# A change to a kernel

A Trainium2 kernel in Tile. Each change is traced through the code before it is run; then its result is given, and at the end why.

## The inputs

From the reference program:

~~~python
D_MODEL = 1024
BATCH = 1
SEQ = 1024
DEPTH = 2
GLA_HEADS = 4
GLA_DK = 32
GLA_DV = 64
GLA_RANK = 16
GLA_GATE_TEMP = 16.0
DIFF_HEADS = 4
DIFF_HD = 64
DIFF_DV = 2 * DIFF_HD
HGRN_HEADS = 4
HGRN_DK = 64
HGRN_DV = 64
CHUNK = 16
Q_BLOCK = 128
ROPE_THETA = 10000.0
EPS = 1e-6
F_FLOOR = 1e-30
GLA_W = GLA_HEADS * GLA_DV
DIFF_W = DIFF_HEADS * DIFF_DV
HGRN_W = HGRN_HEADS * HGRN_DV
MIX_W = GLA_W + DIFF_W + HGRN_W
IN_SIZES = (
    GLA_HEADS * GLA_DK, GLA_HEADS * GLA_DK, GLA_W, GLA_W, GLA_RANK, GLA_RANK,
    DIFF_HEADS * 2 * DIFF_HD, DIFF_HEADS * 2 * DIFF_HD, DIFF_W, DIFF_W,
    HGRN_HEADS * HGRN_DK, HGRN_HEADS * HGRN_DK, HGRN_HEADS * HGRN_DK, HGRN_W, HGRN_W,
)
IN_W = sum(IN_SIZES)
DEPTH_2 = 1
CHUNK_2 = 64
PLE_DIM = 256
D_MIX = D_MODEL
D_CONV = D_MIX // 2
D_LRU = D_MIX - D_CONV
CONV_HEADS = 8
LRU_HEADS = 8
LRU_HEAD_DIM = D_LRU // LRU_HEADS
CONV_WIDTH = 31
LRU_CONV_WIDTH = 4
LRU_C = 8.0
N_GROUPS = 4
EXPERTS_PER_GROUP = 8
TOP_K = 2
def setup_inputs(seed=0):
    out = dict(first_inputs(seed))
    for name, value in second_inputs(seed + 1).items():
        if name != "x":
            out[name + "_2"] = value
    return out
def setup_inputs(seed=0):
    import zlib
    import numpy as np
    out = dict(_drawn_inputs(seed))
    spreads = {}
    factors = {'conv_dw_b_2': 3.787,
     'conv_ln_g_2': 3.069,
     'conv_ln_b_2': 5.168,
     'lru_b_r_2': 46.23,
     'lru_b_i_2': 29.845,
     'b_group_2': 5.073,
     'b_expert_2': 5.536,
     'g_ple_2': 8.0,
     'g_ple_proj_2': 3.886}
    for name, (base, spread) in spreads.items():
        noise = np.random.default_rng([zlib.crc32(name.encode()), seed]).standard_normal(out[name].shape)
        drawn = base * np.exp(spread * noise) if base else spread * noise
        out[name] = __import__('jax').numpy.asarray(drawn.astype(out[name].dtype))
    for name, factor in factors.items():
        out[name] = (out[name] * factor).astype(out[name].dtype)
    return out
~~~

## The kernel

This version passes the check below. Parts that the changes do not touch are left out, as marked.

~~~python
import math
from contextlib import ExitStack, contextmanager, nullcontext
import numpy as np
import concourse.bass as bass
import concourse.tile as tile
from concourse import mybir
from concourse.bass import ds
from concourse._compat import with_exitstack
F32 = mybir.dt.float32
F32R = mybir.dt.float32r
I32 = mybir.dt.int32
BF16 = mybir.dt.bfloat16
U32 = mybir.dt.uint32
AF = mybir.ActivationFunctionType
OP = mybir.AluOpType
AX = mybir.AxisListType
PSUM = bass.MemoryType.PSUM
DRAM = bass.MemoryType.DRAM
S = 1024
D = 1024
EPS = 1e-6
DEPTH = 2
NE = 32
# ... lines 24 to 32 stand in the diff
NB = 2 * S // 128 + NE
ORDER = [q for d in range(DBL) for q in [d] + list(range(DBL + (NE - DBL) * d // DBL, DBL + (NE - DBL) * (d + 1) // DBL))]
def _chunks():
    r = np.arange
    gq, gk, gv, gg, ga, dq, dk, dv, dg, hq, zf, zb, hi, hg = (
        0, 128, 256, 512, 768, 800, 1312, 1824, 2336, 2848, 3104, 3360, 3616, 3872)
    def z(h):
        return np.concatenate([r(zf + 64 * h, zf + 64 * h + 64), r(zb + 64 * h, zb + 64 * h + 64)])
    c = [
        ("g0", r(gg, gg + 256)),
        ("g6", r(hg, hg + 256)),
        ("g2", r(dg, dg + 256)),
        ("g4", r(dg + 256, dg + 512)),
        ("z0", np.concatenate([z(0), z(1)])),
        ("hq", r(hq, hq + 256)),
        ("hi", r(hi, hi + 256)),
        ("z2", np.concatenate([z(2), z(3)])),
        ("gx", r(gq, gq + 256)),
        ("ga", r(ga, ga + 32)),
        ("gv", r(gv, gv + 256)),
        ("dq0", r(dq, dq + 256)),
# ... lines 54 to 68 left out
def _constants():
    cols = []
    def add(name, a):
        a = np.asarray(a, np.float32).reshape(128, -1)
        CONST[name] = (sum(x.shape[1] for x in cols), a.shape[1])
        cols.append(a)
    i = np.arange(128)
    s, t = i[:, None], i[None, :]
    add("ident", np.eye(128))
    add("ones", np.ones((128, 128)))
# ... lines 79 to 86 left out
    one = np.ones((128, 16))
# ... lines 88 to 102 left out
def _vectors(I):
    cols = []
    def add(name, a):
        a = np.asarray(a).reshape(128, -1)
        VEC[name] = (sum(x.shape[1] for x in cols), a.shape[1])
        cols.append(a)
    dup = lambda a: np.concatenate([a, a], 0)
    for l in range(DEPTH):
        bf, bb = I["gla_ba_fwd"][l].reshape(2, 64), I["gla_ba_bwd"][l].reshape(2, 64)
        add(f"ba{l}", np.concatenate([bf, bb], 1).T)
        add(f"lb{l}", dup(I["hgrn_lb_logits"][l].reshape(4, 64).T))
# ... lines 114 to 116 left out
    ch = lambda a: a.reshape(4, 128).T
# ... lines 118 to 132 left out
def pack(I):
# ... lines 134 to 139 left out
    a["wp"] = np.stack([np.concatenate([_kt(I["w_in"][l][:, c]).reshape(-1) for _, c in CHUNKS])
# ... lines 141 to 170 left out
def r32(ap):
    return ap.bitcast(F32)
# ... lines 173 to 175 left out
def kernel_body(ctx: ExitStack, tc: tile.TileContext, A: dict, out: bass.AP, upto=99, dbg=None):
    nc = tc.nc
    V, G, SC, T, SY = nc.vector, nc.gpsimd, nc.scalar, nc.tensor, nc.sync
# ... lines 179 to 185 left out
    cpf = front.enter_context(tc.tile_pool(name="cpf", bufs=1))
    dr = ctx.enter_context(tc.tile_pool(name="dr", bufs=1, space=DRAM))
    SC.preload_act_table_set("natural_log_exp_and_others")
    ident_t = cp.tile([128, 128], F32, name="ident")
# ... lines 190 to 192 left out
    def C(name, n=None):
        o, w = CONST[name]
        return cst[:, o - 128:o - 128 + w]
# ... lines 196 to 198 left out
    ident = ident_t
    epsb = cp.tile([128, 1], F32, name="epsb")
    V.memset(epsb, EPS)
# ... lines 202 to 206 left out
    nlam = cpf.tile([128, 2], F32, name="nlam")
    wdn = cpf.tile([128, 2], F32, name="wdn")
    xd = dr.tile([S, D], F32, name="xd")
    sgd = dr.tile([8, 128, S], F32, name="sgd")
    yd = dr.tile([128, 8, S], F32, name="yd")
# ... lines 212 to 223 left out
    ANY = (AF.Copy, AF.Identity, AF.Square, AF.Abs)
    in_set = {}
    @contextmanager
    def act_set(name, first=False):
        bb = nc.cur_bb.bb
        edge = lambda: mybir.DependencyInfo(mybir.DependencyClass.NoSync, mybir.DependencyReason.DATA)
        ins = SC.preload_act_table_set(name)
        if first:
            tc.keep_in_program_order(ins)
        else:
            for prev in in_set.pop(0):
                tc.add_manual_dep(ins.ins, prev, edge(), reason="act_set")
# ... lines 236 to 238 left out
        for i in users:
            tc.add_manual_dep(i, ins.ins.name, edge(), reason="act_set")
        in_set[0] = [i.name for i in users] + [ins.ins.name]
# ... lines 242 to 244 left out
        SY.dma_start(t, bass.AP(tensor=a.tensor, offset=a.offset + row * D, ap=[[0, 128], [1, D]]))
        return t
    def rstd_of(pool, ss, n, tag):
        v = pool.tile([128, 1], F32, tag=tag, name="rv")
        SC.activation(v, ss, AF.Ln, bias=epsb, scale=1.0 / n)
        SC.activation(v, v, AF.Exp, scale=-0.5)
        return v
    def norm_T(pool, ps, x, wb, i, keep=None, at=None):
        ss = pool.tile([128, 1], F32, tag="ss", name="ss")
        jk = keep if keep is not None else pool.tile([128, D], F32, tag="xn", name="jk")
        SC.activation(jk, x, AF.Square, accum_out=ss)
# ... lines 256 to 261 left out
    def split_T(ps, src, th, tl, i, n):
        for g in range(0, n, 4):
            p = ps.tile([128, 4, 128], F32, tag="mm", name="pT")
            for j in range(4):
                T.transpose(p[:, j, :], src[:, (g + j) * 128:(g + j + 1) * 128], ident)
# ... lines 267 to 269 left out
    def load_w(pool, src, k, w, eng=None, tag="w", parts=2, spool=None, stag="ws"):
        wh = pool.tile([128, k, w], F32R, tag=tag + "h", name="wh")
        wl = pool.tile([128, k, w], F32R, tag=tag + "l", name="wl")
        n = k // parts
        for i in range(parts):
            t = slice(i * n, (i + 1) * n)
            s_ = (spool or pool).tile([128, n, w], F32, tag=stag, name="ws")
# ... lines 277 to 280 left out
    def load_full(pool, spool, src):
        wh = pool.tile([128, 8, D], F32R, tag="fh", name="wfh", bufs=1)
        wl = pool.tile([128, 8, D], F32R, tag="fl", name="wfl", bufs=1)
        for cc in range(4):
            for i in range(2):
                sl = (slice(None), slice(i * 4, i * 4 + 4), slice(cc * 256, cc * 256 + 256))
                s_ = spool.tile([128, 4, 256], F32, tag="ws", name="ws")
# ... lines 288 to 292 left out
        T.matmul(ps, ah, bh, start=first, stop=False)
        T.matmul(ps, ah, bl, start=False, stop=False)
        T.matmul(ps, al, bh, start=False, stop=last)
    def feat(ps_pool, w, c0, m, half):
        wh, wl = w
# ... lines 298 to 302 left out
    def tokm(ps_pool, w, n, i, c0=0, at=None, tag="acc"):
        wh, wl = w
# ... lines 305 to 313 left out
        SC.activation(b, b, AF.Exp, scale=-1.0)
        SC.activation(b, b, AF.Ln, bias=1.0)
        SC.activation(b, b, AF.Exp, scale=-1.0)
# ... lines 317 to 319 left out
        V.tensor_tensor(b, b, x, op=OP.mult)
# ... lines 321 to 329 left out
    def banks(n):
        b = stack()
        return [b] + [b.enter_context(tc.tile_pool(name=f"{t}{n}", bufs=k, space=PSUM))
                      for t, k in (("pa", 3), ("pm", 3), ("po", 2))]
    wst = stack()
    wp = wst.enter_context(tc.tile_pool(name="w0", bufs=2))
    bk, pa, pm, po = banks(0)
    with tc.tile_pool(name="p0", bufs=2) as p0:
# ... lines 338 to 353 left out
    V.tensor_scalar(dl, dl, 1.0, None, op0=OP.add)
# ... lines 355 to 360 left out
    def scan_prep(sw, l, lg, Q, K, hgrn, fi, Qi, dst, j):
# ... lines 362 to 367 left out
            V.tensor_tensor_scan(c[:, t], C("ones"), lg[:, t], 0.0, op0=OP.mult, op1=OP.add)
        sm = sw.tile([128, 32], F32, tag="sm", name="sm")
# ... lines 370 to 405 left out
        SC.activation(e, d, AF.Exp, scale=sc)
        SC.activation(d, d, AF.Exp, scale=-sc)
# ... lines 408 to 412 left out
        X = lambda k: bc(ex[:, k, :nb, None], [128, nb, bl])
# ... lines 414 to 421 left out
    def scan_intra(sw, ps, o, hgrn, v, hv, j):
# ... lines 423 to 432 left out
        for hh in range(1 if hgrn else 2):
# ... lines 434 to 436 left out
            pf = ps.tile([128, 4, 128], F32, tag="mm", name="pf")
# ... lines 438 to 469 left out
    def finish(pool, ps, f, half, oT, sq, onesm, dstf, tag="mm", eng=V):
        t = slice(half * 512, half * 512 + 512)
        sg = pool.tile([128, 512], F32, tag="sg", name="sg", bufs=1)
        SY.dma_start(sg, sgd[f][:, t])
        G.tensor_tensor(oT, oT, sg, op=OP.mult)
        p = ps.tile([128, 512], F32, tag=tag, name="pN")
        T.matmul(p, onesm, sq, start=True, stop=True)
        SC.activation(sq, p, AF.Ln, bias=epsb)
        SC.activation(sq, sq, AF.Exp, scale=-0.5)
        eng.tensor_tensor(oT, oT, sq, op=OP.mult)
# ... lines 480 to 498 left out
    def general_scans(l):
        fl = nc.values_load(flagi[0:1, l:l + 1], min_val=0, max_val=1, skip_runtime_bounds_check_because="0 or 1")
        st = ExitStack()
        wp = st.enter_context(tc.tile_pool(name=f"xw{l}", bufs=1))
# ... lines 503 to 506 left out
        with tc.If(fl > 0):
# ... lines 508 to 518 left out
            for n in range(6):
# ... lines 520 to 551 left out
                ones = C("ones")[:, 0:2] if hgrn else C("hone")
                with tc.For_i(0, 64) as dv:
# ... lines 554 to 563 left out
                    s_ = t_("s")
# ... lines 565 to 574 left out
            for f in (0, 1, 6, 7):
                for j in range(2):
                    t = slice(j * 512, j * 512 + 512)
                    oT, sq = t_("v", (128, 512)), t_("z", (128, 512))
                    for hh in range(2):
                        src = osd[4 + f, :, hh, t] if f < 2 else osd[2 * (f - 6) + hh, :, 0, t]
                        SY.dma_start(oT[hh * 64:hh * 64 + 64], src)
                    SC.activation(sq, oT, AF.Square)
                    finish(gp, pm, f, j, oT, sq, C("b64"), lambda y, t: SY.dma_start(yd[:, f, t], y))
        st.close()
    def small_constants():
        lam = VC("lam")
        SC.activation(sp[:, 0], lam, AF.Abs)
        SC.activation(sp[:, 0], sp[:, 0], AF.Exp, scale=-1.0)
        SC.activation(sp[:, 0], sp[:, 0], AF.Ln, bias=1.0)
# ... lines 590 to 594 left out
        with tc.tile_pool(name="lq", bufs=1) as lqp:
# ... lines 596 to 599 left out
            for l in range(DEPTH):
                li = 0.8 - 0.6 * math.exp(-0.3 * l)
                for i in range(2):
                    V.scalar_tensor_tensor(lt_, lqs[:, l, 2 * i], 1.0, lqs[:, l, 2 * i + 1],
                                           op0=OP.mult, op1=OP.mult, accum_out=la[:, i:i + 1])
                SC.activation(la, la, AF.Exp)
                V.tensor_sub(nlam[:, l:l + 1], la[:, 1:2], la[:, 0:1])
                V.tensor_scalar(nlam[:, l:l + 1], nlam[:, l:l + 1], -li, None, op0=OP.add)
                V.tensor_scalar(wdn[:, l:l + 1], VC(f"dn{l}"), 1.0 - li, None, op0=OP.mult)
    for l in range(DEPTH):
        p1 = stack()
        st = p1.enter_context(tc.tile_pool(name=f"st{l}", bufs=2))
        sv = p1.enter_context(tc.tile_pool(name=f"sv{l}", bufs=1))
        sw = p1.enter_context(tc.tile_pool(name=f"sw{l}", bufs=1))
        def gates(f0):
            w = load_w(wp, wsrc(l, f"g{f0}"), 8, 256)
            wn = VC(f"gn{l}") if f0 == 0 else VC(f"hn{l}") if f0 == 6 else wdn[:, l:l + 1]
            for ff in range(2):
                for half in range(2):
                    p = feat(pa, w, ff * 128, 128, half)
                    g = sigm(st, p, [128, 512])
                    V.scalar_tensor_tensor(g, p, wn, g, op0=OP.mult, op1=OP.mult)
                    SY.dma_start(sgd[f0 + ff][:, half * 512:half * 512 + 512], g)
        def spill_q(p, n, half, scale):
            g = st.tile([128, 512], F32, tag="q", name="g")
            SC.activation(g, p, AF.Copy, scale=scale)
# ... lines 626 to 637 left out
        def hgrn_gate(h, zc, j):
            pz = sw.tile([128, 512], F32, tag="tmp", bufs=4, name="pz")
            SC.activation(pz, zc, AF.Exp, scale=-1.0, accum_out=far[:, 2, h * 2 + j:h * 2 + j + 1])
            SC.activation(zc, pz, AF.Ln, bias=1.0)
            SC.activation(zc, zc, AF.Exp, scale=-1.0)
            V.scalar_tensor_tensor(pz, pz, oml[:, l, h:h + 1], zc, op0=OP.mult, op1=OP.mult)
            lg = sw.tile([128, 512], F32, tag="tmp", bufs=4, name="lg")
            SC.activation(lg, zc, AF.Ln, bias=lbs[:, l, h:h + 1], scale=oml[:, l, h:h + 1])
            return lg, pz
        def scan_out(hgrn, f, parts, v, hvs):
            for half in range(2):
                oT = sw.tile([128, 512], F32, tag="oT", name="oT", bufs=1)
                sq = sw.tile([128, 512], F32, tag="sq", name="sq", bufs=1)
                p = po.tile([128, 4, 128], F32, tag="o", name="pO")
                for c in range(4):
                    n = half * 4 + c
                    if hgrn:
                        for hh, (As, s_, qi) in enumerate(parts):
                            q0 = hh * 64
                            T.matmul(p[q0:q0 + 64, c, :], v[:, n, hvs[hh]:hvs[hh] + 64], As[half][0][:, c, :],
                                     start=True, stop=False)
                            T.matmul(p[q0:q0 + 64, c, :], s_[:, n, :], qi[:, n * 128:(n + 1) * 128],
                                     start=False, stop=True)
                    else:
                        As, s_, qi = parts[0]
                        for hh in range(2):
                            q0 = hh * 64
                            T.matmul(p[q0:q0 + 64, c, :], v[:, n, hvs[hh]:hvs[hh] + 64], As[half][hh][:, c, :],
                                     start=True, stop=False)
                        T.matmul(p[:, c, :], s_[:, n, :], qi[:, n * 128:(n + 1) * 128], start=False, stop=True)
                pf = p.rearrange("p c t -> p (c t)")
                SC.activation(oT, pf, AF.Copy)
                SC.activation(sq, pf, AF.Square)
                finish(sw, pm, f, half, oT, sq, C("b64"), lambda y, t: SY.dma_start(yd[:, f, t], y))
        hiv = sv.tile([128, 8, 256], F32, tag="vv", name="hiv")
        def hgrn_pair(hp, zs):
            with tc.high_priority(AHEAD):
                Sp = sw.tile([128, 2, 8, 64], F32, tag="S", name="S")
                lgk = {}
                for hh in range(2):
                    h = 2 * hp + hh
                    qi = sw.tile([128, S], F32, tag="Qi", name="Qi", bufs=2)
                    g8 = sw.tile([128, 8], F32, tag="g8", name="g8", bufs=2)
                    U = sw.tile([128, 8, 64], F32, tag="U", name="U", bufs=1)
                    As = []
                    for j in range(2):
                        t = slice(j * 512, j * 512 + 512)
                        lg, kk = hgrn_gate(h, zs[hh * 2 + j], j)
                        Q = load_dup(h // 2, (h % 2) * 64, j, "Q")
                        o = scan_prep(sw, l, lg, Q, kk, True, h * 2 + j, qi[:, t], {"g": g8}, j)
                        a, pU = scan_intra(sw, pm, o, True, hiv, h * 64, j)
                        SC.activation(U[:, j * 4:j * 4 + 4, :], pU, AF.Copy)
                        As.append(a)
                    lgk[hh] = (As, scan_states(Sp[:, hh], U, g8), qi)
# ... lines 692 to 699 left out
        for i in range(8):
            p = tokm(pa, wi, 256, i)
            SC.activation(hiv[:, i, :], p[:, :256], AF.Copy)
# ... lines 703 to 716 left out
        for half in range(2):
            t = slice(half * 512, half * 512 + 512)
            p = feat(pa, wg, 0, 32, half)
            SC.activation(gaT[:, t], p[:32], AF.Copy)
        wv = load_w(wp, wsrc(l, "gv"), 8, 256)
        gvv = sv.tile([128, 8, 256], F32, tag="vv", name="gvv")
        for i in range(8):
            p = tokm(pa, wv, 256, i)
            SC.activation(gvv[:, i, :], p[:, :256], AF.Copy)
        with tc.high_priority(AHEAD):
            for tt in range(2):
                qi = sw.tile([128, S], F32, tag="Qi", name="Qi", bufs=2)
                g8 = sw.tile([128, 8], F32, tag="g8", name="g8", bufs=2)
                U = sw.tile([128, 8, 128], F32, tag="U", name="U", bufs=1)
                As = []
                for j in range(2):
                    t = slice(j * 512, j * 512 + 512)
                    p = pm.tile([128, 512], F32, tag="mm", name="pu")
                    T.matmul(p, wa_sb[:, l, tt, :], gaT[:, t], start=True, stop=True)
# ... lines 736 to 738 left out
                    SC.activation(au, p, AF.Abs, bias=ba)
                    V.tensor_scalar(mu, p, ba, 0.0, op0=OP.add, op1=OP.min)
                    SC.activation(au, au, AF.Exp, scale=-1.0)
                    SC.activation(au, au, AF.Ln, bias=1.0)
                    lg = sw.tile([128, 512], F32, tag="tmp", bufs=4, name="lg")
                    V.tensor_sub(lg, mu, au)
                    Q, K = load_dup(2, tt * 64, j, "Q"), load_dup(3, tt * 64, j, "K32")
                    o = scan_prep(sw, l, lg, Q, K, False, 8 + tt * 2 + j, qi[:, t], {"g": g8}, j)
                    a, pU = scan_intra(sw, pm, o, False, gvv, tt * 128, j)
                    for hh in range(2):
                        V.tensor_scalar(U[:, j * 4:j * 4 + 4, hh * 64:hh * 64 + 64], pU[:, :, hh * 64:hh * 64 + 64],
                                        C("hone")[:, hh:hh + 1], None, op0=OP.mult)
                    As.append(a)
                Sg = sw.tile([128, 8, 128], F32, tag="S", name="S")
                s_ = scan_states(Sg, U, g8)
                scan_out(False, tt, [(As, s_, qi)], gvv, [tt * 128, tt * 128 + 64])
# ... lines 755 to 758 left out
        def place(at, shape, dt, **kw):
            if at[1] in ("st", "sh"):
                kw["bufs"] = 2
            return at[0].tile(shape, dt, tag=at[1], name="pl", **kw)
        def rope(n, hp, i, w, acc, tr, at, eng=G):
# ... lines 764 to 771 left out
            eng.tensor_tensor(t1[:, 0::2], t1[:, 0::2], t2[:, 1::2], op=OP.subtract)
            eng.tensor_tensor(t1[:, 1::2], t1[:, 1::2], t2[:, 0::2], op=OP.add)
# ... lines 774 to 776 left out
            for hh in range(2):
                for ii in range(2):
                    T.transpose(pT[:, hh, ii * 128:ii * 128 + 128],
                                asm[0][:, ii, hh * 4:hh * 4 + 4].rearrange("p b d -> p (b d)"), ident)
            h = place(at[2], [128, 2, 256], F32)
            rope.last = SC.activation(h, pT, AF.Copy, scale=0.125 if n == 0 else 1.0)
# ... lines 783 to 785 left out
        def values(hp, i, w, acc, at):
            p = tokm(acc[0], w, 256, i, tag=acc[1])
            h = place(at[2], [128, 256], F32)
            SC.activation(h, p[:, :256], AF.Copy)
            SY.dma_start(dvd[2 * hp:2 * hp + 2, :, i * 128:i * 128 + 128].rearrange("h p c -> p h c"),
                         h.rearrange("p (h c) -> p h c", h=2))
        at1 = ((st, "q"), (st, "t2r"), (st, "sgb"))
        for n, nm in enumerate(("dq", "dk")):
            w = load_w(wp, wsrc(l, f"{nm}0"), 8, 256)
            for i in range(8):
                rope(n, 0, i, w, (pa, "acc"), (pa, "acc"), at1)
        w = load_w(wp, wsrc(l, "dv0"), 8, 256)
        for i in range(8):
            values(0, i, w, (pa, "acc"), at1)
        wq1 = load_w(wp, wsrc(l, "dq1"), 8, 256)
        if l == 0 and "sgd" in dbg:
            SY.dma_start(dbg["sgd"], sgd)
        p1.close()
        bk.close()
        general_scans(l)
        if upto < 2:
            return
        hst = stack()
        hp_ = hst.enter_context(tc.tile_pool(name=f"ah{l}", bufs=1))
        p2 = stack()
        aw = p2.enter_context(tc.tile_pool(name=f"aw{l}", bufs=2))
# ... lines 812 to 817 stand in the diff
            else:
                a = 2 if h == 2 else 6
                Q, K, v = r32(ATh[:, a:a + 2]), r32(ATl[:, a]), r32(ATl[:, a + 1])
            if h == 0:
                Q = Q.rearrange("p (c k) t -> p c (k t)", c=2)
                v = v.rearrange("p k t -> p (k t)")
            else:
                K = K.rearrange("p (c t) -> p c t", c=2)
            loads = []
            for d_ in range(2):
                rows = slice(d_ * 64, d_ * 64 + 64)
                loads.append(lambda rows=rows: SY.dma_start(Q[rows], qd[h]))
# ... lines 830 to 896 stand in the diff
            def step(n, i):
                if n not in got:
                    got[n] = load_w(wp, wsrc(l, ("dq1", "dk1", "dv1")[n]), 8, 256)
                if n < 2:
                    rope(n, 1, i, got[n], (tp, "t"), (tp, "t"), at2, V if n == 0 and i < 4 else G)
                else:
                    values(1, i, got[n], (tp, "t"), at2)
                if i == 2 and n < 2:
                    with tc.issue_after(rope.last.ins):
                        got[n + 1] = load_w(wp, wsrc(l, ("dq1", "dk1", "dv1")[n + 1]), 8, 256)
            return [lambda n=n, i=i: step(n, i) for n in range(3) for i in range(8)]
        wo = {}
        def wo_load(cc):
            tags = {2: ("QS", "KH"), 3: ("KL", "v")}.get(cc, ("wh", "wl"))
            wh, wl = ((wp if cc < 2 else hp_).tile([128, 8, 256], F32R, tag=t, name="wo") for t in tags)
            wo[cc] = (wh, wl)
# ... lines 913 to 922 stand in the diff
        def next_loads(h):
            l_ = ops[h + 1]["loads"] if h + 1 in ops else []
            return [l_.pop(0) for _ in range(min(PER, len(l_)))]
        ops = {0: head_prep(0)}
# ... lines 927 to 933 stand in the diff
            else:
# ... lines 935 to 950 stand in the diff
        p3 = stack()
        yp = p3.enter_context(tc.tile_pool(name=f"oy{l}", bufs=1))
        xp = p3.enter_context(tc.tile_pool(name=f"ox{l}", bufs=2))
        bk, pa, pm, po = banks(l + 1)
        wpost = row_bc(yp, 2 + l, "wpost")
        wnext = row_bc(yp, 1 if l == 0 else 4, "wnext")
        def projected(i):
            r0 = slice(i * 128, (i + 1) * 128)
            jk = xp.tile([128, 512], mybir.dt.bfloat16, tag="jk", name="jk", bufs=1)
            ss = xp.tile([128, 2], F32, tag="ss2", name="ss")
            for j, t in enumerate(("st", "sh")):
                ym = hp_.tile([128, 4, 128], F32, tag=t, name="ym", bufs=2)
                f = slice(4 * j, 4 * j + 4)
                SY.dma_start(ym, yd[:, f, r0])
                SC.activation(ATh[:, f, r0], ym, AF.Copy)
                V.tensor_tensor(ATl[:, f, r0], ym, r32(ATh[:, f, r0]), op=OP.subtract)
            ps = []
            for c in range(2):
                p = po.tile([128, 512], F32, tag="o", name="pK") if c else pa.tile([128, 512], F32, tag="acc", name="pK")
                for n in range(2):
                    wh, wl = wo[2 * c + n]
                    for k in range(8):
                        mm3(p[:, n * 256:n * 256 + 256], ATh[:, k, r0], ATl[:, k, r0], wh[:, k, :], wl[:, k, :],
                            k == 0, k == 7)
                SC.activation(jk, p, AF.Square, accum_out=ss[:, c:c + 1])
                ps.append(p)
            return i, ss, ps
        def normed(i, ss, ps):
            r0 = slice(i * 128, (i + 1) * 128)
# ... lines 980 to 987 left out
            G.tensor_tensor(x, x, y, op=OP.add)
# ... lines 989 to 992 left out
        late = projected(0)
        for i in range(8):
            now = projected(i + 1) if i < 7 else None
            normed(*late)
            late = now
# ... lines 998 to 1001 left out
    def half(j):
        return slice(j * 512, j * 512 + 512)
# ... lines 1004 to 1008 left out
    bt = bst.enter_context(tc.tile_pool(name="bt", bufs=1))
# ... lines 1010 to 1022 left out
    def conv_tile(f):
        w = load_w(wp, A["w2in"][f], 8, 256, G)
        u = shifted("u")
        for j in range(2):
            us = u[:, 32 + j * 512:544 + j * 512]
            SC.activation(us, feat(pa, w, 0, 128, j), AF.Copy)
            sg = bt.tile([128, 512], F32, tag="sg", name="sgc", bufs=2)
            SC.activation(sg, feat(pa, w, 128, 128, j), AF.Sigmoid)
            G.tensor_tensor(us, us, sg, op=OP.mult)
        for t in (half(0), half(1)) if f == 0 else (slice(0, S),):
            y, at = Y[f][:, t], lambda k: u[:, 2 + k + t.start:2 + k + t.stop]
            SC.activation(y, at(0), AF.Identity, scale=cw[:, f, 0:1], bias=VC("cb")[:, f:f + 1])
# ... lines 1035 to 1037 left out
        SC.activation(z, u[:, 32:32 + S], AF.Copy, scale=cw[:, f, 30:31])
        for k in range(31 - POOL_TAPS, 30):
            q = bt.tile([128, S], F32, tag="tap", name="tap", bufs=2)
            SC.activation(q, u[:, 2 + k:2 + k + S], AF.Copy, scale=cw[:, f, k:k + 1])
            G.tensor_tensor(z, z, q, op=OP.add)
        V.tensor_tensor(Y[f], Y[f], z, op=OP.add)
    def lru_gates(f, behind=None):
        w = load_w(wp, A["w2in"][4 + f], 8, 256, G)
        u = shifted("ul")
        ge = L[f]
        for j in range(2):
            SC.activation(u[:, 32 + j * 512:544 + j * 512], feat(pa, w, 0, 128, j), AF.Copy)
        for j in range(2):
            with tc.issue_after(behind.ins) if behind else nullcontext():
# ... lines 1052 to 1054 left out
            SC.activation(gx, p, AF.Copy)
            SC.activation(g, p, AF.Square)
            V.tensor_scalar(g, g, 0.044715, 1.0, op0=OP.mult, op1=OP.add)
            G.tensor_tensor(g, g, gx, op=OP.mult)
            SC.activation(g, g, AF.Sigmoid, scale=2.0 * math.sqrt(2.0 / math.pi))
            G.tensor_tensor(gx, gx, g, op=OP.mult)
        uu = bt.tile([128, 32 + S], F32, tag="u", name="uu", bufs=4)[:, :S]
        SC.activation(uu, u[:, 29:29 + S], AF.Identity, scale=lw[:, f, 0:1], bias=VC("lcb")[:, f:f + 1])
# ... lines 1063 to 1066 left out
        for j in range(2):
            t = half(j)
            p = pm.tile([128, 512], F32, tag="mm", name="pr")
            T.matmul(p, lwri[:, 0, f, :], uu[:, t], start=True, stop=True)
            SC.activation(r_[:, t], p, AF.Sigmoid, bias=VC("br")[:, f:f + 1])
            p = pm.tile([128, 512], F32, tag="mm", name="pi")
            T.matmul(p, lwri[:, 1, f, :], uu[:, t], start=True, stop=True)
            ig = bt.tile([128, 512], F32, tag="g", name="ig", bufs=2)
            SC.activation(ig, p, AF.Sigmoid, bias=VC("bi")[:, f:f + 1])
            G.tensor_tensor(uu[:, t], uu[:, t], ig, op=OP.mult)
        SC.activation(m, r_, AF.Tanh, scale=sp[:, 1, f:f + 1])
        return r_, m, uu
    def lru_scan(f, r_, m, uu, eng):
        return list(lru_parts(f, r_, m, uu, eng))
    def lru_parts(f, r_, m, uu, eng):
        a2 = bt.tile([128, S], F32, tag="tap", name="a2", bufs=2)
        yield SC.activation(a2, r_, AF.Exp, scale=sp[:, 3, f:f + 1])
        V.scalar_tensor_tensor(m, a2, 1.0, m, op0=OP.add, op1=OP.mult)
        yield SC.activation(r_, r_, AF.Exp, scale=sp[:, 2, f:f + 1])
        yield SC.activation(m, m, AF.Ln, scale=2.0 ** 40, bias=cns[:, 1:2])
        yield SC.activation(m, m, AF.Exp, scale=0.5, bias=cns[:, 0:1])
        eng.tensor_tensor(uu, uu, m, op=OP.mult)
        V.tensor_tensor_scan(uu, r_, uu, 0.0, op0=OP.mult, op1=OP.add)
        eng.tensor_tensor(L[f], L[f], uu, op=OP.mult)
    def conv_stats():
        pmu, pvar = ([po.tile([128, 512], F32, tag="o", name=n) for j in range(2)] for n in ("pmu", "pvar"))
        for j in range(2):
            for f in range(4):
                T.matmul(pmu[j], C("ones"), Y[f][:, half(j)], start=f == 0, stop=f == 3)
        for j in range(2):
            for f in range(4):
                y = Y[f][:, half(j)]
                V.scalar_tensor_tensor(y, pmu[j], -1.0 / 512, y, op0=OP.mult, op1=OP.add)
                sq = bt.tile([128, 512], F32, tag="sg", name="sq", bufs=2)
                SC.activation(sq, y, AF.Square)
                conv_stats.last = T.matmul(pvar[j], C("ones"), sq, start=f == 0, stop=f == 3)
        return pvar
    def conv_norm(ps):
        for j in range(2):
            rs = bt.tile([128, 512], F32, tag="sg", name="rsl", bufs=2)
            SC.activation(rs, ps[j], AF.Ln, bias=epsb, scale=1.0 / 512)
            SC.activation(rs, rs, AF.Exp, scale=-0.5)
            for f in range(4):
                V.tensor_tensor(Y[f][:, half(j)], Y[f][:, half(j)], rs, op=OP.mult)
    def conv_silu():
        for f in range(4):
            g, b = VC("lng")[:, f:f + 1], VC("lnb")[:, f:f + 1]
            for j in range(2):
                y = Y[f][:, half(j)]
                sg = bt.tile([128, 512], F32, tag="sg", name="sgl", bufs=2)
                SC.activation(sg, y, AF.Sigmoid, scale=g, bias=b)
                V.tensor_scalar(y, y, g, b, op0=OP.mult, op1=OP.add)
                V.tensor_tensor(y, y, sg, op=OP.mult)
    def split_y(f):
# ... lines 1121 to 1123 left out
        else:
            SC.activation(ATh[:, f, :], y, AF.Copy)
        (V if f % 2 else G).tensor_tensor(ATl[:, f, :], y, r32(ATh[:, f, :]), op=OP.subtract)
    with act_set("sigmoid_and_others", True):
        for f in range(4):
            conv_tile(f)
        with tc.high_priority(LRU_AHEAD):
            ops = [lru_gates(0), lru_gates(1)]
    with tc.high_priority(2 * LRU_AHEAD):
        stats = conv_stats()
    with act_set(EXPLN):
        with tc.high_priority(LRU_AHEAD):
            for f in range(2):
                lru_scan(f, *ops[f], G)
        with tc.high_priority(2 * LRU_AHEAD):
            conv_norm(stats)
    with act_set("sigmoid_and_others"):
        with tc.high_priority(LRU_AHEAD // 3):
            ops = [lru_gates(2), lru_gates(3, conv_stats.last)]
# ... lines 1143 to 1145 left out
    two = [lru_parts(f + 2, *ops[f], V) for f in range(2)]
# ... lines 1147 to 1165 left out
    rings = [xw.enter_context(tc.tile_pool(name="raw", bufs=4, side="right"))]
    turn = [0]
    def raw():
        j = turn[0] % 10
        turn[0] += 1
# ... lines 1171 to 1173 left out
    def raw_r(shape):
        j = turn[0] % 10
        turn[0] += 1
        return rings[j >= 4].tile(shape, F32R, tag="raw", name="raw_r")
    pTh, pTl = raw_r([128, 8, 2, 128]), raw_r([128, 8, 2, 128])
    def ple_T(i):
        p = pm.tile([128, 2, 128], F32, tag="mm", name="ppT")
        for k in range(2):
            T.transpose(p[:, k, :], p_raw[:, i, k * 128:(k + 1) * 128], ident)
        SC.activation(pTh[:, i], p, AF.Copy)
        V.tensor_sub(pTl[:, i], p, r32(pTh[:, i]))
    b2 = stack()
    xp = b2.enter_context(tc.tile_pool(name="cx", bufs=2))
# ... lines 1187 to 1191 left out
        load_x.last = SY.dma_start(x, xd[i * 128:(i + 1) * 128, :])
# ... lines 1193 to 1197 left out
        SY.dma_start(rbb, bass.AP(tensor=A["rb"].tensor, offset=A["rb"].offset, ap=[[0, 128], [1, 36]]))
# ... lines 1199 to 1204 left out
    def half_product(i, c):
# ... lines 1206 to 1209 left out
        for k in range(8):
            for n in range(2):
                wh, wl = wch[2 * c + n]
# ... lines 1213 to 1242 left out
    late = projected(0)
    for i in range(8):
        now = projected(i + 1) if i < 7 else None
        routed(*late)
        late = now
# ... lines 1248 to 1260 left out
    r2 = ctx.enter_context(tc.tile_pool(name="r2", bufs=1))
# ... lines 1262 to 1271 left out
    run = r2.tile([128, 256], F32, name="run")
# ... lines 1273 to 1281 left out
    def slots(pool, ps, blk, pos, nb, dst, tags=("ohp", "ohb", "val", "tok"), **vb):
        ohp = []
        for n in range(2):
            ohp.append(pool.tile([128, 8, 128], BF16, tag=tags[0], name="ohp", bufs=2))
# ... lines 1286 to 1303 left out
        ins = V.tensor_scalar(dst[:, 0], t[:, 1], 0.0, None, op0=OP.max)
# ... lines 1305 to 1308 left out
    ew = ews.enter_context(tc.tile_pool(name="ew", bufs=2))
    rings.append(xw.enter_context(tc.tile_pool(name="raw2", bufs=6, side="right")))
    ewx = xw.enter_context(tc.tile_pool(name="ewx", bufs=3, side="right"))
    first = []
    def first_weights(n):
        src = A[n][0].rearrange("(k p) f -> p k f", p=128)
        for c in range(2):
            s_ = raw()
# ... lines 1317 to 1320 left out
    eps = stack()
    ept = eps.enter_context(tc.tile_pool(name="ept", bufs=2, space=PSUM))
    whs = [xw.enter_context(tc.tile_pool(name="ewh", bufs=2, side="right"))]
    wturn = [0]
    def split(s_, eng):
        j = wturn[0] % 4
        wturn[0] += 1
        w = whs[j >= 2].tile([128, 2, 4, 512], F32R, tag="w", name="ews")
        SC.activation(w[:, 0], s_, AF.Copy)
        eng.tensor_tensor(w[:, 1], s_, r32(w[:, 0]), op=OP.subtract)
        return w[:, 0], w[:, 1]
    with tc.tile_pool(name="rw", bufs=1) as rw, tc.tile_pool(name="rp", bufs=1, space=PSUM) as rp, \
            tc.tile_pool(name="pp", bufs=4, space=PSUM) as pp:
# ... lines 1334 to 1340 left out
        before = t_("before", [128, 128])
# ... lines 1342 to 1349 left out
        V.tensor_reduce(gm, gl, axis=AX.X, op=OP.max)
        ge = t_("ge", [128, 8, 4])
        V.tensor_tensor(ge, gl, bc(gm, [128, 8, 4]), op=OP.subtract)
        SC.activation(ge, ge, AF.Exp)
        gs = t_("gs", [128, 8, 1])
        V.tensor_reduce(gs, ge, axis=AX.X, op=OP.add)
# ... lines 1356 to 1366 left out
        V.tensor_reduce(gm, ge, axis=AX.X, op=OP.max)
# ... lines 1368 to 1374 left out
        V.tensor_reduce(em, es, axis=AX.X, op=OP.max)
        ee = t_("ee", [128, 8, 8])
        V.tensor_tensor(ee, es, bc(em, [128, 8, 8]), op=OP.subtract)
# ... lines 1378 to 1388 left out
        V.tensor_tensor(both, oh[0], oh[1], op=OP.add)
# ... lines 1390 to 1401 left out
        V.scalar_tensor_tensor(key, cnt, 32.0, e32, op0=OP.mult, op1=OP.subtract)
        V.memset(key[:, 0:1], 1e6)
        sq = t_("sqm", [128, 32, 32])
        V.tensor_tensor(sq, bc(key[:, None, :], [128, 32, 32]), bc(key[:, :, None], [128, 32, 32]), op=OP.is_gt)
        rnk = t_("rnk", [128, 32])
        V.tensor_reduce(rnk, sq, axis=AX.X, op=OP.add)
        off = t_("off", [128, 32])
        V.scalar_tensor_tensor(off, rnk, float(DBL), rnk, op0=OP.min, op1=OP.add)
# ... lines 1410 to 1416 left out
        V.tensor_scalar(no, place, 128.0, None, op0=OP.is_ge)
        V.scalar_tensor_tensor(pos, no, -128.0, place, op0=OP.mult, op1=OP.add)
        V.tensor_tensor(blk, first_blk, no, op=OP.add)
        nok = t_("nok", [128, 2, 8])
        V.tensor_scalar(nok, first_blk, 2.0 * DBL, None, op0=OP.is_ge)
        V.tensor_tensor(nok, nok, no, op=OP.mult)
        V.tensor_scalar(no, pos, 128.0, None, op0=OP.is_ge)
        V.tensor_tensor(nok, nok, no, op=OP.max)
# ... lines 1425 to 1444 left out
        V.tensor_tensor(den, pr[0], pr[1], op=OP.add)
        V.reciprocal(den, den)
        V.tensor_tensor(den, den, gs, op=OP.mult)
# ... lines 1448 to 1450 left out
        for c in range(2):
            wh = ew.tile([128, 2, 512], F32R, tag="xh", name="wpleh", bufs=3)
            wl = ew.tile([128, 2, 512], F32R, tag="xl", name="wplel", bufs=3)
# ... lines 1454 to 1478 left out
        SC.activation(ess, ess, AF.Exp, scale=-0.5)
# ... lines 1480 to 1486 left out
    whs.append(xw.enter_context(tc.tile_pool(name="ewh2", bufs=2, side="right")))
    eph = eps.enter_context(tc.tile_pool(name="eph", bufs=4, space=PSUM))
    epy = eps.enter_context(tc.tile_pool(name="epy", bufs=2, space=PSUM))
    def rows_T(src, n, th, tl, m):
        for g in range(0, m, 4):
# ... lines 1492 to 1494 left out
            last = (SC.activation(th[:, g:g + 4, :n], p[:, :, :n], AF.Copy),
# ... lines 1496 to 1499 left out
        G.indirect_dma_start(out=xb[:n], out_offset=None, in_=hfd,
                             in_offset=bass.IndirectOffsetOnAxis(ap=idx, axis=0))
        return xb
    class Expert:
        def __init__(self, e, blocks):
            self.e, self.blocks = e, blocks
        def load(self, name):
            src = A[name][ds(self.e, 1)].rearrange("o (k p) f -> p (o k) f", p=128)
            r = []
            for c in range(2):
                s_ = raw()
# ... lines 1511 to 1520 left out
        def product(self, raws):
            ps = [eph.tile([128, 512], F32, tag="h", name="h") for _ in self.blocks]
            for c in range(2):
                wh, wl = raws[c] if isinstance(raws[c], tuple) else split(raws[c], V)
# ... lines 1525 to 1538 left out
        def down(self, raws):
            Y2 = []
            for (xb, n, dst), hs in zip(self.blocks, self.hs):
# ... lines 1542 to 1544 left out
                Y2.append((hh, hl, ew.tile([128, D], F32, tag="ys", name="ys")))
            for c in range(2):
                wh, wl = split(raws[c], G if c else V)
# ... lines 1548 to 1555 left out
    def ranked(q):
        b = q + min(q, DBL)
        rows = [128, 128] if q < DBL else [ROOM[q]]
# ... lines 1559 to 1571 left out
    for j, q in enumerate(ORDER):
        x.gate(x.load("w3") if j else w3)
        late = x
# ... lines 1575 to 1592 left out
        V.tensor_tensor_scan(pe_, one, nb_, 0.0, op0=OP.mult, op1=OP.add)
# ... lines 1594 to 1599 left out
        V.tensor_scalar(bei, be, 31.0, None, op0=OP.min)
        V.tensor_tensor(pe_, pe_, nb_, op=OP.subtract)
# ... lines 1602 to 1634 left out
    xp = fin.enter_context(tc.tile_pool(name="fx", bufs=2))
# ... lines 1636 to 1664 left out
    def gated(i, x, et, xh, xl):
        last = i == 7
        s2 = xp.tile([128, 4], F32, tag="s2", name="s2")
        for q in range(4):
            if q % 2 == 0 or last:
                p = pa.tile([128, 512], F32, tag="acc", name="pG")
            wh, wl = w[q]
# ... lines 1672 to 1674 left out
            if q % 2 or last:
                n = 256 if last else 512
                t = slice(q * 256 + 256 - n, q * 256 + 256)
                sg = sigm(xp, p[:, :n], [128, n])
# ... lines 1679 to 1695 left out
    with act_set(EXPLN, True):
        now = combined(0, *begin)
# ... lines 1698 to 1707 left out
def kernel(**inputs):
# ... lines 1709 to 1717 left out
    for i, (shape, dtype) in enumerate(_OUTS):
        dt = mybir.dt.from_np(np.dtype(dtype))
        outs.append(nc.dram_tensor(f"out_{i}_dram", shape, dt, kind="ExternalOutput").ap())
# ... lines 1721 to 1724 left out
~~~

## The check

Each version is built for the chip and then run in the instruction-level simulator with its race detector on. The run must end, and the outputs must be finite and agree with the reference within bounds. A version can fail by a data race, a semaphore race, a deadlock, NaN or inf, wrong values, a read of memory that it has not written, or a refusal by the build. The simulator fills memory that was never written with NaN and refuses most reads of bytes that still belong to an earlier tile. Tile gives a tile its slot at its first write; tiles of one tag take their slots in the order in which the code first writes them, while other ready work may be reordered; a deadlock over slots is found when the kernel is built.

## Change 1, to the kernel above

~~~diff
--- before.py
+++ after.py
@@ -24,9 +24,9 @@
 ROOM = [256] * 6 + [128] * 7 + [96] * 7 + [64] * 12
 DBL = ROOM.count(256)
 AHEAD = 600
-Q_PER_TILE = 8
-PRELOAD = (3, 2, 2)
-PER = 2
+Q_PER_TILE = 5
+PRELOAD = (5, 2, 2)
+PER = 3
 LRU_AHEAD = 300
 POOL_TAPS = 6
 FAR = 36.0
@@ -812,6 +812,8 @@
         sc_ = p2.enter_context(tc.tile_pool(name=f"as{l}", bufs=2, space=PSUM))
         tp = p2.enter_context(tc.tile_pool(name=f"at{l}", bufs=3, space=PSUM))
         op_ = p2.enter_context(tc.tile_pool(name=f"ao{l}", bufs=1, space=PSUM))
+        identeps = aw.tile([128, 128], F32, name="identeps", bufs=1)
+        V.tensor_scalar(identeps, ident, EPS, None, op0=OP.mult)
         def head_prep(h):
             if h == 0:
                 Q, K, v = (hp_.tile([128, n, 512], F32, tag=t, name=t) for t, n in (("QS", 4), ("KH", 2), ("v", 2)))
@@ -830,67 +832,103 @@
                 loads.append(lambda rows=rows, d_=d_: SY.dma_start(K[rows], kd[h, :, :, d_ * 512:d_ * 512 + 512]))
             loads.append(lambda: SY.dma_start(v, dvd[h]))
             return {"h": h, "ops": (Q, K, v.rearrange("p (k d) -> p k d", k=8)), "loads": loads}
-        def scores(st, i):
+        turn = {}
+        def put(eng, *calls):
+            for f in calls:
+                with tc.issue_after(turn[eng].ins) if eng in turn else nullcontext():
+                    turn[eng] = f()
+        def scores(q, c):
+            st, i, sm = q["st"], q["i"], q["sm"]
             Q, K = st["ops"][:2]
-            sm = aw.tile([128, 8], F32, tag="sm", name="sm", bufs=3)
-            e = []
-            for c in range(2):
-                p = sc_.tile([128, 2, 512], F32, tag="s", name="pS")
-                for kc in range(2):
-                    rows = slice(kc * 64, kc * 64 + 64)
-                    scores.last = T.matmul(p[:, kc, :], Q[rows, c, i * 128:(i + 1) * 128], K[rows, c, :],
-                                           start=True, stop=True)
-                pf = p.rearrange("p a b -> p (a b)")
-                V.tensor_reduce(sm[:, c:c + 1], pf, axis=AX.X, op=OP.max, negate=True)
-                ec = aw.tile([128, S], F32, tag=f"e{c}", name=f"e{c}", bufs=3)
-                SC.activation(ec, pf, AF.Exp, bias=sm[:, c:c + 1], accum_out=sm[:, 2 + c:3 + c])
-                e.append(ec)
-            return i, e, sm
-        def combine(st, i, e, sm):
-            qh, qi, qp = i // 4, i % 4, i // 2
+            p = sc_.tile([128, 2, 512], F32, tag="s", name="pS")
+            for kc in range(2):
+                rows = slice(kc * 64, kc * 64 + 64)
+                put("pe", lambda: T.matmul(p[:, kc, :], Q[rows, c, i * 128:(i + 1) * 128], K[rows, c, :],
+                                           start=True, stop=True))
+            pf = p.rearrange("p a b -> p (a b)")
+            put("dve", lambda: V.tensor_reduce(sm[:, c:c + 1], pf, axis=AX.X, op=OP.max, negate=True))
+            ec = aw.tile([128, S], F32, tag=f"e{c}", name=f"e{c}", bufs=3)
+            put("act", lambda: SC.activation(ec, pf, AF.Exp, bias=sm[:, c:c + 1], accum_out=sm[:, 2 + c:3 + c]))
+            q["e"].append(ec)
+        def combine(q):
+            st, sm, e = q["st"], q["sm"], q["e"]
+            qi = q["i"] % 4
             if qi == 0:
-                st["eps"] = aw.tile([128, 4], F32, tag="eps", name="eps", bufs=2)
+                st["dg"] = aw.tile([128, 4, 128], F32, tag="dg", name="dg", bufs=2)
+            dg = q["dg"] = st["dg"]
+            put("dve",
+                lambda: V.reciprocal(sm[:, 4:5], sm[:, 3:4]),
+                lambda: V.scalar_tensor_tensor(sm[:, 5:6], sm[:, 4:5], nlam[:, l:l + 1], sm[:, 2:3], op0=OP.mult,
+                                               op1=OP.mult),
+                lambda: V.scalar_tensor_tensor(e[0], e[1], sm[:, 5:6], e[0], op0=OP.mult, op1=OP.add),
+                lambda: V.tensor_scalar(dg[:, qi], identeps, sm[:, 2:3], sm[:, 2:3], op0=OP.mult, op1=OP.mult))
+        def turned(q, g):
+            st, i, e = q["st"], q["i"], q["e"]
+            if i % 2 == 0:
+                st["w"] = st.get("w", [])[:2 * g] if g else []
+                st["w"].append(aw.tile([128, 4, 256], F32, tag="wT", name="wT", bufs=4))
+            p = tp.tile([128, 4, 128], F32, tag="t", name="pW")
+            for j in range(4):
+                kt = g * 4 + j
+                put("pe", lambda: T.transpose(p[:, j, :], e[0][:, kt * 128:(kt + 1) * 128], ident))
+            w = st["w"][g]
+            put("act", lambda: SC.activation(w[:, :, (i % 2) * 128:(i % 2) * 128 + 128], p, AF.Copy))
+            q["w"] = st["w"]
+        def weighted(q):
+            st, qp = q["st"], q["i"] // 2
+            if qp % 2 == 0:
                 st["pO"] = op_.tile([128, 512], F32, tag="o", name="pO")
-            if i % 2 == 0:
-                st["w"] = []
-            V.tensor_scalar(st["eps"][:, qi:qi + 1], sm[:, 2:3], sm[:, 2:3], EPS, op0=OP.mult, op1=OP.mult)
-            V.reciprocal(sm[:, 4:5], sm[:, 3:4])
-            V.scalar_tensor_tensor(sm[:, 5:6], sm[:, 4:5], nlam[:, l:l + 1], sm[:, 2:3], op0=OP.mult, op1=OP.mult)
-            V.scalar_tensor_tensor(e[0], e[1], sm[:, 5:6], e[0], op0=OP.mult, op1=OP.add)
-            for g in range(2):
-                if i % 2 == 0:
-                    st["w"].append(aw.tile([128, 4, 256], F32, tag="wT", name="wT", bufs=4))
-                p = tp.tile([128, 4, 128], F32, tag="t", name="pW")
-                for j in range(4):
-                    kt = g * 4 + j
-                    T.transpose(p[:, j, :], e[0][:, kt * 128:(kt + 1) * 128], ident)
-                st["wT"] = SC.activation(st["w"][g][:, :, (i % 2) * 128:(i % 2) * 128 + 128], p, AF.Copy)
-            if i % 2 == 0:
-                return
-            v = st["ops"][2]
+            pO, v, w = st["pO"], st["ops"][2], q["w"]
             cs = slice((qp % 2) * 256, (qp % 2) * 256 + 256)
             for kt in range(8):
-                T.matmul(st["pO"][:, cs], v[:, kt, :], st["w"][kt // 4][:, kt % 4, :], start=kt == 0, stop=kt == 7)
-            if qi < 3:
-                return
-            t = slice(qh * 512, qh * 512 + 512)
-            f = 2 + st["h"]
-            oT = aw.tile([128, 512], F32, tag="oT", name="oT", bufs=1)
-            sq = aw.tile([128, 512], F32, tag="sq", name="sq", bufs=1)
+                put("pe", lambda: T.matmul(pO[:, cs], v[:, kt, :], w[kt // 4][:, kt % 4, :], start=kt == 0,
+                                           stop=kt == 7))
+            q["pO"] = pO
+        def squared(q):
+            oT = q["oT"] = aw.tile([128, 512], F32, tag="oT", name="oT", bufs=1)
+            sq = q["sq"] = aw.tile([128, 512], F32, tag="sq", name="sq", bufs=1)
             sg = aw.tile([128, 512], F32, tag="sg", name="sg", bufs=1)
-            SY.dma_start(sg, sgd[f][:, t])
-            SC.activation(oT, st["pO"], AF.Copy)
-            SC.activation(sq, st["pO"], AF.Square, scale=128 ** -0.5)
-            p = tp.tile([128, 512], F32, tag="t", name="pN")
-            for n in range(4):
-                c = slice(n * 128, n * 128 + 128)
-                V.scalar_tensor_tensor(sq[:, c], ident, st["eps"][:, n:n + 1], sq[:, c], op0=OP.mult, op1=OP.add)
-            T.matmul(p, C("ones"), sq, start=True, stop=True)
+            qh = q["i"] // 4
+            SY.dma_start(sg, sgd[2 + q["st"]["h"]][:, qh * 512:qh * 512 + 512])
+            put("act",
+                lambda: SC.activation(sq, q["pO"], AF.Square, scale=128 ** -0.5),
+                lambda: SC.activation(oT, q["pO"], AF.Copy))
+            dg = q["dg"]
+            G.tensor_tensor(sq, sq, dg.rearrange("p n q -> p (n q)"), op=OP.add)
             G.tensor_tensor(oT, oT, sg, op=OP.mult)
-            SC.activation(sq, p, AF.Ln)
-            SC.activation(sq, sq, AF.Exp, scale=-0.5)
-            V.tensor_tensor(oT, oT, sq, op=OP.mult)
-            SY.dma_start(yd[:, f, t], oT)
+        def summed(q):
+            p = q["pN"] = tp.tile([128, 512], F32, tag="t", name="pN")
+            put("pe", lambda: T.matmul(p, C("ones"), q["sq"], start=True, stop=True))
+        def headnorm(q):
+            sq, oT, qh = q["sq"], q["oT"], q["i"] // 4
+            put("act",
+                lambda: SC.activation(sq, q["pN"], AF.Ln),
+                lambda: SC.activation(sq, sq, AF.Exp, scale=-0.5))
+            G.tensor_tensor(oT, oT, sq, op=OP.mult)
+            SY.dma_start(yd[:, 2 + q["st"]["h"], qh * 512:qh * 512 + 512], oT)
+        def period(now, qs):
+            def back(n):
+                return qs[-1 - n] if len(qs) > n else None
+            qs.append(now)
+            b1, b2, b3, b4, b5 = (back(n) for n in range(1, 6))
+            if b4 and b4["i"] % 4 == 3:
+                squared(b4)
+            if b5 and b5["i"] % 4 == 3:
+                summed(b5)
+            if now:
+                scores(now, 0)
+            if b1:
+                combine(b1)
+            if b2:
+                turned(b2, 0)
+            if now:
+                scores(now, 1)
+            if b2:
+                turned(b2, 1)
+            if b3 and b3["i"] % 2 == 1:
+                weighted(b3)
+            if b5 and b5["i"] % 4 == 3:
+                headnorm(b5)
         def other_projections():
             got = {0: wq1}
             at2 = ((hp_, "st"), (aw, "sg"), (hp_, "sh"))
@@ -913,10 +951,16 @@
             def part(i):
                 s_ = wp.tile([128, 2, 256], F32, tag="ws", name="wos")
                 SY.dma_start(s_, A["wo"][l][cc][:, i * 2:i * 2 + 2])
-                (SC.copy if i % 2 else V.tensor_copy)(wh[:, i * 2:i * 2 + 2], s_)
-                G.tensor_tensor(wl[:, i * 2:i * 2 + 2], s_, r32(wh[:, i * 2:i * 2 + 2]), op=OP.subtract)
+                def split():
+                    put("dve", lambda: V.tensor_copy(wh[:, i * 2:i * 2 + 2], s_))
+                    G.tensor_tensor(wl[:, i * 2:i * 2 + 2], s_, r32(wh[:, i * 2:i * 2 + 2]), op=OP.subtract)
+                splits.append(split)
             return [lambda i=i: part(i) for i in range(4)]
+        splits = []
         def run(n):
+            for f in splits[:]:
+                splits.remove(f)
+                f()
             for _ in range(n):
                 if steps:
                     steps.pop(0)()
@@ -927,7 +971,7 @@
         for load in ops[0]["loads"]:
             load()
         proj = other_projections()
-        late = None
+        qs = []
         for h in range(4):
             if h == 0:
                 steps = proj
@@ -935,16 +979,16 @@
                 steps = wo_load(2) + wo_load(3) if h == 1 else wo_load(h - 2)
             per = Q_PER_TILE if h == 0 else 1
             for i in range(8):
-                now = (ops[h],) + scores(ops[h], i)
-                if late:
-                    combine(*late)
-                late = now
+                period({"st": ops[h], "i": i, "e": [],
+                        "sm": aw.tile([128, 8], F32, tag="sm", name="sm", bufs=4)}, qs)
                 if h < 3 and i == PRELOAD[h]:
                     ops[h + 1] = head_prep(h + 1)
                 for load in next_loads(h):
                     load()
                 run(per)
-        combine(*late)
+        for _ in range(5):
+            period(None, qs)
+            run(0)
         p2.close()
         if upto < 3:
             return
~~~

### Trace

1. The diff, in order.
 - Constants: `Q_PER_TILE` 8 to 5, `PRELOAD[0]` 3 to 5, `PER` 2 to 3.
 - New `identeps` [128,128] in `aw`, written by VectorE.
 - `scores`/`combine` become stages chained by `put`: `scores`, `combine`, `turned`, `weighted`, `squared`, `summed`, `headnorm`, driven by `period`. New tag `dg` [128,4,128] bufs 2 replaces `eps`; `sm` goes from 3 to 4 bufs.
 - `wo_load`: the split of a `ws` tile is deferred into `splits`, on VectorE and GpSimd.
 - Main loop: `qs`, one `period` per tile, then five draining periods.

2. Do the constants break the operands of later heads? `other_projections` gives 24 steps. With 5 per trip, trips 0 to 4 run 5, 5, 5, 5, 4, so every read of `ATh`/`ATl` by a projection is traced by trip 4. `head_prep(1)` comes at trip 5 and its loads overwrite part of `ATh`/`ATl` after those reads. A head has five loads (two Q, two K, one v): 3 at trip 5, 2 at trip 6, done before trip 8. Any overlap is an ordinary tracked WAR in program order.

3. `a = 2 if h == 2 else 6` gives heads 1 and 3 the same columns. Does head 3 land on head 1's v too early? Head 1 is tiles 8 to 15. Tile 15 is `b3`, hence `weighted`, in period 18, which is h=2, i=2. `PRELOAD[2]` is 2, and `head_prep(3)` stands after `period(...)` in that trip. The last `v[:, kt, :]` read is traced before the first overwriting DMA: closed.

4. Head 0's tiles in `hp_` (QS, KH, v) are reused by `wo_load(2)` and `wo_load(3)` in h=1. Head 0's Q and K are last read in period 7; its v in period 10, by `weighted` of tile 7. `wo_load(2)` parts run at trips 8 to 11 with splits one `run` later, so QS and KH are first rewritten at trip 9. `wo_load(3)` takes KL and v; its first part is trip 12 and first split trip 13, later than period 10. The eighth split runs at trip 16. The last of `wo_load(1)` is issued at trip 27 and split at trip 28; `run(0)` would drain any remainder. No `wo` quarter stays unwritten.

5. `ws` slots: a part's DMA fills one, and the next `run` traces the split before the next part, so at most two are live. `i`, `s_`, `wh` and `wl` in `split` belong to each call of `part` or `wo_load`, so the late call sees the right ones.

6. Slots of the stages, by period n:
 - `e0` and `e1`, 3 bufs: tile n is written in period n; `e0` of n-3 was last read by `turned` in period n-1.
 - `sm`, 4 bufs: last read by `combine` in period n+1.
 - `dg`, 2 bufs: group g is written in periods 4g+1 to 4g+4, read by `squared` in 4g+7; the third group starts at 4g+9.
 - `wT`, 4 bufs: the pair of even tile i is filled in i+2 and i+3, read by `weighted` in i+4. Period i+4 first fills the next pair, so two pairs, four tiles, are live; the third comes at i+6.
 - `oT`, `sq`, 1 buf: periods 4g+7 to 4g+8, next at 4g+11.
 Each needed release has its readers earlier in code order.

7. PSUM: `s` 2 tiles of 2 banks, `t` 3 banks, `o` 1 bank: 8. Does `pN` starve the transposes? Period 4g+8 takes `pN`, then `pW` for g=0 and g=1: three tiles in three slots. `headnorm` frees `pN` at the end, before `run`'s rope takes another. `pO` of group g is written in 4g+4 and 4g+6, read in 4g+7, and retaken at 4g+8. The second half's `start=True` clears bits over the bank, but the Trainium skill's PSUM page says the data stay, and the first half's chain is already complete.

8. Can `put` form a cycle? It adds an edge from each chained instruction to the previous one of the same key, which was traced earlier. Data edges and the releases in steps 6 and 7 also point back in code order, so all edges follow the trace and none closes a loop. Ordering edges replace no data synchronisation; Tile still tracks each tile. The lambdas are called inside `put`, before loop variables move. `put` needs each builder to return an object with `.ins`; printed lines show that for `T.matmul` and `SC.activation`, not for `V.reciprocal` or `T.transpose`.

9. Does `st["w"]` keep both halves? For even i, g=0 gives a list of one; g=1 takes `[:2]` of it and appends, a new list of two, assigned to `q["w"]`. Odd i reads that list, and `weighted` runs only for odd i, so `w[kt // 4]` has entries 0 and 1, both column halves written by ACT copies.

10. Is the epsilon the same? Formerly `ident * (s*s*EPS)` was added to block n of `sq`. Now `dg[:, qi]` is `identeps * s * s`, with s = `sm[:, 2:3]` per partition, the same diagonal. `qi` 0 to 3 fill all four blocks, so `squared` adds no unwritten bytes. `identeps` is written before any `combine`. The GpSimd add has SBUF operands only, which its page requires since it cannot touch PSUM; it reads `sq` after ACT wrote it, a tracked cross-engine dependency. Weights, scale and final multiply are unchanged.

11. Draining: tile 31 is `b1` in period 32, `b2` in 33, `b3` in 34, `b4` in 35, `b5` in 36. Five calls cover exactly these; `None` entries fail the `if` tests. In a first period `back` returns `None` for short lists. All eight halves of `yd` are stored before `projected` loads them.

12. Names: removed `scores.last`, `st["wT"]` and `late` have no later reader printed; `late` is assigned anew before its use. `turn = {}` shares a name with the later `turn = [0]`, but no `put` runs after that reassignment. The nested `split` is local.

13. Space: `dg` adds 4096 bytes, `identeps` 512, a fourth `sm` little, less the old `eps`. The total cannot be formed, since several pools are left out.

14. Forecast: slots, order and values close. The riskiest new access is head 3's load over head 1's v, closed by the last read of that v being traced in period 18, before the load. What remains open is SBUF room and the return value of a builder, neither shown to fail. A pass is expected.

Verdict before the run: it passes the check (chance of passing: 77 in 100).

### Result

The version passed the check.

## Why change 1 passed

A near version read memory that it had not written, or went out of bounds:

~~~text
RuntimeError: Attempt to read data for sbuf tensor dg_6250 (id: 667) accessed memory that's potentially conflicting with
  - ki_3021 (line 427, id: 387)
~~~

From that version to this one:

~~~diff
--- before.py
+++ after.py
@@ -856,4 +856,5 @@
             if qi == 0:
                 st["dg"] = aw.tile([128, 4, 128], F32, tag="dg", name="dg", bufs=2)
+            dg = q["dg"] = st["dg"]
             put("dve",
                 lambda: V.reciprocal(sm[:, 4:5], sm[:, 3:4]),
@@ -861,5 +862,5 @@
                                                op1=OP.mult),
                 lambda: V.scalar_tensor_tensor(e[0], e[1], sm[:, 5:6], e[0], op0=OP.mult, op1=OP.add),
-                lambda: V.tensor_scalar(st["dg"][:, qi], identeps, sm[:, 2:3], sm[:, 2:3], op0=OP.mult, op1=OP.mult))
+                lambda: V.tensor_scalar(dg[:, qi], identeps, sm[:, 2:3], sm[:, 2:3], op0=OP.mult, op1=OP.mult))
         def turned(q, g):
             st, i, e = q["st"], q["i"], q["e"]
@@ -893,5 +894,5 @@
                 lambda: SC.activation(sq, q["pO"], AF.Square, scale=128 ** -0.5),
                 lambda: SC.activation(oT, q["pO"], AF.Copy))
-            dg = q["st"]["dg"]
+            dg = q["dg"]
             G.tensor_tensor(sq, sq, dg.rearrange("p n q -> p (n q)"), op=OP.add)
             G.tensor_tensor(oT, oT, sg, op=OP.mult)
~~~

The riskiest place is the gap between filling `dg` and reading it. `combine` of tiles 4g to 4g+3 fills blocks 0 to 3 in periods 4g+1 to 4g+4, but `squared` reads them in period 4g+7. Meanwhile `combine` of tile 4g+4, in period 4g+5, can rebind `st["dg"]` when it belongs to the same head. The printed code guards this with `dg = q["dg"] = st["dg"]`, run in each tile's own `combine`, and with `dg = q["dg"]` in `squared`: tile 4g+3 keeps its own group's tile.

The near version read `q["st"]["dg"]`. For tile 3, in period 7, that name already meant the second group's tile. Only blocks 0 and 1 were written, by tiles 4 and 5 in periods 5 and 6. Blocks 2 and 3 follow in periods 7 and 8, and in period 7 `squared` stands before `combine`. The GpSimd add of all four blocks therefore met bytes still belonging to `ki_3021`, which matches the message about `dg_6250`. The message does not name the instruction, but that add is the only printed instruction that reads `dg`.

The deciding rule comes from the check and the message: most reads of bytes that still belong to an earlier tile are refused, the read by this GpSimd add among them. With `bufs=2` the captured tile also causes no deadlock over slots, since a third group would start at 4g+9, after the read in period 4g+7.

On a chip. No chip run of this version is shown, and a pass in the simulator leaves that open.

The trace in hindsight. The forecast was right. Steps 6 and 10 decided it: the periods for `dg` are correct, but neither asks which tile the name means at `squared`. Step 10's "so `squared` adds no unwritten bytes" holds only because `q["dg"]` was captured, a line the trace never named.

One false statement, in step 10: "Weights, scale and final multiply are unchanged". The final multiply moved from `V.tensor_tensor(oT, oT, sq, op=OP.mult)` to `G.tensor_tensor`; its product is the same. Step 7's "before `run`'s rope takes another" names a case that does not arise: by step 2 the projections end at trip 4, and the first `pN` is taken in period 8.

The result settles step 8's doubt about the builders' return values and step 13's about SBUF room, whose total rested on left-out pools.

To carry over. When a change delays the read of a tile held in shared state, find every rebinding of that name between the last write and the read, and check that the reader kept the tile of its own group.
